# A change to a kernel

A Trainium2 kernel in raw Bass. Each change is traced through the code before it is run; then its result is given, and at the end why.

## The inputs

From the reference program:

~~~python
D_MODEL = 2048
BATCH = 1
SEQ = 256
DEPTH = 1
MLA_HEADS = 8
QK_NOPE = 128
QK_ROPE = 64
V_HEAD = 128
Q_LORA = 512
KV_LORA = 512
ROPE_THETA = 10000.0
Q_BLOCK = 128
GDN_HEADS = 8
GDN_DK = 128
GDN_DV = 128
CONV_WIDTH = 4
CHUNK = 64
GDN_QK = GDN_HEADS * GDN_DK
GDN_V = GDN_HEADS * GDN_DV
CONV_CH = 2 * GDN_QK + GDN_V
D_FF = ((8 * D_MODEL // 3 + 255) // 256) * 256
EPS = 1e-6
IN_SIZES = (Q_LORA, KV_LORA, QK_ROPE, GDN_QK, GDN_QK, GDN_V, GDN_V, GDN_HEADS, GDN_HEADS, 2 * D_MODEL)
IN_WIDTH = Q_LORA + KV_LORA + QK_ROPE + 2 * GDN_QK + 2 * GDN_V + 2 * GDN_HEADS + 2 * D_MODEL
GRID_W = 64
MIX_WIDTH = D_MODEL
CONV_WIDTH_2 = MIX_WIDTH // 2
NA_HEADS = 16
NA_HEAD_DIM = (MIX_WIDTH - CONV_WIDTH_2) // NA_HEADS
NA_WIDTH = NA_HEADS * NA_HEAD_DIM
CONV_KERNEL = 31
WIN_ROWS_MAX = 8
WIN_COLS = 16
D_FF_2 = 4 * D_MODEL
IN_COLS = 2 * CONV_WIDTH_2 + 3 * NA_WIDTH
RMS_EPS = 1e-6
LN_EPS = 1e-5
NEG_INF = -1e30
_drawn_inputs = setup_inputs
def setup_inputs(seed=0):
    out = dict(first_inputs(seed))
    for name, value in second_inputs(seed + 1).items():
        if name != "x":
            out[name + "_2"] = value
    return out
def setup_inputs(seed=0):
    import zlib
    import numpy as np
    out = dict(_drawn_inputs(seed))
    spreads = {}
    factors = {'b_ada': 4.874,
     'norm_mix': 8.0,
     'norm_ffn': 8.0,
     'q_a_norm': 8.0,
     'kv_a_norm': 8.0,
     'gdn_norm': 8.0,
     'b_dw_2': 4.215,
     'conv_ln_b_2': 7.949,
     'rpb_2': 8.0}
    for name, (base, spread) in spreads.items():
        noise = np.random.default_rng([zlib.crc32(name.encode()), seed]).standard_normal(out[name].shape)
        drawn = base * np.exp(spread * noise) if base else spread * noise
        out[name] = jnp.asarray(drawn.astype(out[name].dtype))
    for name, factor in factors.items():
        out[name] = (out[name] * factor).astype(out[name].dtype)
    return out
~~~

## The kernel

This version passes the check below. Parts that the changes do not touch are left out, as marked.

~~~python
import numpy as np
import concourse.bass as bass
from concourse import mybir
from contextlib import ExitStack
T = 256
NRAW, NHL = 5, 3
LAG, EVLAG, AHEAD = 3, 4, 2
N_TILES = 6864
N_ADA = 192
WOUT_ORDER = [8, 9, 10, 11, 12, 13, 14, 0, 1, 2, 3, 4, 5, 6, 7, 15]
GROUPS = 4
ERA = 17
HAND = 4
TAPS = 4
COLS = {}
_n = 0
# ... lines 17 to 23 stand in the diff
CONSTS = {}
_n = 0
for _name, _w in (("ident", 128), ("ones", 128), ("tri", 128), ("ch", 128), ("lm", 768), ("mm", 256), ("nm", 256),
# ... lines 27 to 29 left out
NCONST = _n
def const_array():
    a = np.zeros((128, NCONST), np.float32)
    def put(name, v):
        o, w = CONSTS[name]
        a[:, o:o + w] = v
# ... lines 36 to 60 left out
    def wait_ge(self, *signals):
        for s in signals:
            if s is None:
                continue
            if isinstance(s, list):
                self.wait_ge(*s)
            elif s[1] > self.passed.get(s[0], 0):
                self.e.wait_ge(self.sem[s[0]], s[1])
                self.passed[s[0]] = s[1]
class Walk:
    def __init__(self, mine):
        self.mine = mine
        self.count = {}
# ... lines 74 to 76 left out
    def do(self, step, sem, *a, n=1, **k):
        at = self.count.get(sem, 0)
        self.count[sem] = at + n
        if step in self.mine:
            self.mine[step](*a, **(dict(k, at=at) if n > 1 else k))
        return (sem, at + n)
    def load(self, step, sem, *a, **k):
        at = self.count.get(sem, 0)
        self.count[sem] = at + 16
        if step in self.mine:
# ... lines 87 to 93 stand in the diff
        self.busy.append(p)
        try:
            next(p[1])
# ... lines 97 to 110 left out
    def need(self, lst, i):
        while lst[i] is None:
            self.force()
        return lst[i]
# ... lines 115 to 118 left out
    def __init__(self, walk, items, free=None):
        self.walk, self.items = walk, items
        self.free = [free for _ in items]
        self.idle = list(range(len(items)))
    def get(self):
        while not self.idle:
            self.walk.force()
        i = self.idle.pop(0)
        return i, self.items[i], self.free[i]
    def release(self, i, *signals):
        self.free[i] = list(signals)
        assert i not in self.idle
        self.idle.append(i)
def run(gen):
    for _ in gen:
        pass
def whole(gen):
    while True:
        try:
            next(gen)
        except StopIteration as end:
            return end.value
def stagger(gens, width=3):
    active = []
    gens = list(gens)
    while gens or active:
        if gens and len(active) < width:
            active.append(gens.pop(0))
        for g in list(active):
            try:
                next(g)
            except StopIteration:
                active.remove(g)
# ... lines 152 to 158 stand in the diff
    f32r = mybir.dt.float32r
    i32 = mybir.dt.int32
# ... lines 161 to 163 left out
    add, sub, mult = ALU.add, ALU.subtract, ALU.mult
    ctx = ExitStack()
    with ctx:
        def sb(name, shape, dt=f32):
# ... lines 168 to 173 left out
        H2 = sb("H2", [128, 16, 512], f32r)
        GBT = nc.alloc_sbuf_tensor_at("GBT", [128, 16, 256], f32, offset=h2_at)
        CO = sb("CO", [128, NCOLS])
        CN = sb("CN", [128, NCONST])
        MOD = sb("MOD", [128, 96])
        SC = sb("SC", [128, 256])
# ... lines 180 to 188 left out
        BANK = [ctx.enter_context(nc.psum_tensor(f"BK{i}", [128, 512], f32)) for i in range(8)]
        S = {n: ctx.enter_context(nc.semaphore("s_" + n)) for n in SIGNALS + LOADS}
        def col(name, j=0, w=1):
            return CO[:, COLS[name][0] + j:COLS[name][0] + j + w]
        def cn(name, a=0, b=None):
            o, w = CONSTS[name]
            return CN[:, o + a:o + (w if b is None else b)]
# ... lines 196 to 220 left out
        R12, R1, ACC2 = B3[:, 0, :], B3[:, 1, :], B3[:, 2, :]
# ... lines 222 to 237 left out
        def sync(e):
            q = Engine(e, S)
            def load_cols():
                e.dma_start(CO[:, :], cols_d).then_inc(S["cols"], 16)
            def load_consts(a, b, free):
                q.wait_ge(free)
                e.dma_start(CN[:, a:b], consts_d[:, a:b]).then_inc(S["consts"], 16)
# ... lines 245 to 251 left out
            def load_ada(slot, i, split):
                q.wait_ge(split)
                e.dma_start(RAW[:, slot, :], wada[i]).then_inc(S[f"raw{slot}"], 16)
            def load_unit(slot, u, split):
                q.wait_ge(split)
                e.dma_start(RAW[:, slot, :], wst[u]).then_inc(S[f"raw{slot}"], 16)
            def load_bias(i, masked):
                q.wait_ge(masked)
                e.dma_start(BB[i % 4], bias_d[i]).then_inc(S[f"bias{i % 4}"], 16)
# ... lines 261 to 266 left out
        def tensor(e):
# ... lines 268 to 279 left out
            def mod_sum(bk, acc, summed, free, consts):
# ... lines 281 to 284 left out
            def stat_add(bk, t, first, last, square, free):
                q.wait_ge(square, free)
                e.matmul(bk[:, 0:256], cn("ones"), t, start=first, stop=last).then_inc(S["st_p"], 1)
            def stat_sum(bk, tail, squares, free):
                q.wait_ge(squares, free)
                r = e.matmul(bk[:, 0:256], cn("ones"), SQ[:, 0, :], start=True, stop=not tail)
# ... lines 291 to 296 stand in the diff
            def rope_turn(bk, src, ready, free):
                q.wait_ge(ready, free)
                e.matmul(bk[:, 0:256], cn("rot"), src, start=True, stop=True).then_inc(S["ev_p"], 1)
            def ba_turn(bk, ready, free):
# ... lines 301 to 304 left out
            def cumulate(bk, gates, free):
                q.wait_ge(gates, free)
                e.matmul(bk[:, 0:16], cn("tri"), GG, start=True, stop=True)
                e.matmul(bk[:, 16:32], cn("ch"), GG, start=True, stop=True).then_inc(S["l2_p"], 1)
            def row_sum(bk, n, t, first, last, square, free):
                q.wait_ge(square, free)
                e.matmul(bk[0:8, 0:256], cn("slide", 7 - n, 15 - n), t, start=first, stop=last).then_inc(S["l2_p"], 1)
# ... lines 312 to 316 left out
            def g_spread(bk, src, ready, free):
                q.wait_ge(ready, free)
                e.matmul(bk[:, :], cn("ones"), src, start=True, stop=True).then_inc(S["gd_p"], 1)
# ... lines 320 to 379 left out
            def conv_sum(bk, ready, free):
                q.wait_ge(ready, free)
                for j in range(8):
                    r = e.matmul(bk[:, 0:256], cn("ones"), CA[j], start=(j == 0), stop=(j == 7))
                r.then_inc(S["cv_p"], 1)
# ... lines 385 to 391 stand in the diff
                      conv_sum=conv_sum, conv_square_sum=conv_square_sum))
        def scalar(e):
            q = Engine(e, S)
            def c_sigmoid(cols):
                q.wait_ge(cols)
                e.activation(SC[:, 16:32], col("c", 0, 16), ACT.Sigmoid).then_inc(S["pre_a"], 1)
# ... lines 398 to 403 left out
            def split_hi(hi, src, bias, scale, ready, free):
                q.wait_ge(ready, free)
                if bias is not None:
                    e.activation(hi, src, ACT.Identity, bias=bias).then_inc(S["ev_a"], 1)
                else:
                    e.activation(hi, src, ACT.Copy, scale=1.0 if scale is None else scale).then_inc(S["ev_a"], 1)
            def tanh(dst, src, scale, ready, free=None):
                q.wait_ge(ready, free)
                e.activation(dst, src, ACT.Tanh, scale=scale).then_inc(S["ev_a"], 1)
            def sigmoid(dst, src, ready, free):
                q.wait_ge(ready, free)
                e.activation(dst, src, ACT.Sigmoid).then_inc(S["ev_a"], 1)
# ... lines 416 to 424 stand in the diff
                q.wait_ge(ready, before)
                e.activation(dst, src, ACT.Sin).then_inc(S["pre_a"], 1)
            def beta(ready):
                q.wait_ge(ready)
                e.activation(m28(BETA), BA_T.rearrange("p (m h) -> p m h", m=2)[:, :, 0:8], ACT.Sigmoid).then_inc(S["l2_a"], 1)
            def softplus(ready, at):
                q.wait_ge(ready)
                e.activation(SPE, SPE, ACT.Exp, scale=-1.0).then_inc(S["l2_a"], 1)
                q.wait_ge(("l2_a", at + 1))
                e.activation(SPE, SPE, ACT.Ln, bias=1.0).then_inc(S["l2_a"], 1)
                e.activation(EA, col("A_log", 0, 8), ACT.Exp).then_inc(S["l2_a"], 1)
            def gate_exp(ready, at):
# ... lines 437 to 439 left out
            def row_square(t, src, ready, free):
                q.wait_ge(ready, free)
                e.activation(t, src, ACT.Square).then_inc(S["l2_a"], 1)
            def soft_exp(p, c, ready):
                q.wait_ge(ready)
                e.activation(p, p, ACT.Exp, bias=SM[:, c:c + 1], accum_out=SM[:, c + 1:c + 2]).then_inc(S["at_a"], 1)
# ... lines 446 to 454 left out
            def conv_square(t, j, ready, free):
                q.wait_ge(ready, free)
                e.activation(t, CA[j], ACT.Square).then_inc(S["cv_a"], 1)
            def conv_tanh(y, t, ready, free):
# ... lines 459 to 465 stand in the diff
            def c_silu(ready, cols):
                q.wait_ge(ready, cols)
                e.tensor_tensor(SC[:, 0:16], SC[:, 16:32], col("c", 0, 16), mult).then_inc(S["pre_v"], 1)
            def halve(name, n, cols):
                q.wait_ge(cols)
                e.tensor_scalar(col(name, 0, n), col(name, 0, n), 0.5, None, mult).then_inc(S["pre_v"], 1)
            def norm_product(cols):
                q.wait_ge(cols)
                e.tensor_tensor(FP, col("final_norm", 0, 16), col("pre_mix", 0, 16), mult).then_inc(S["pre_v"], 1)
            def ada_first(acc, slot, raw, c, free):
                q.wait_ge(raw, c, free)
                e.tensor_scalar(acc, RAW[:, slot, :], SC[:, 0:1], None, mult).then_inc(S["ada"], 1)
            def ada_next(acc, slot, t, raw, before):
                q.wait_ge(raw, before)
                e.scalar_tensor_tensor(acc, RAW[:, slot, :], SC[:, t:t + 1], acc, mult, add).then_inc(S["ada"], 1)
# ... lines 481 to 483 left out
            def mod_add(o, bk, summed, cols):
                q.wait_ge(summed, cols)
                e.tensor_tensor(MOD[:, 8 * o:8 * o + 8], bk[:, 0:8], col("b_ada", 8 * o, 8), add).then_inc(S["mod_v"], 1)
            def mod_add2(g, bk, summed, cols):
                q.wait_ge(summed, cols)
                e.tensor_tensor(m2h(MOD[:, 0:32])[:, :, 4 * g:4 * g + 4], m2h(bk[:, 0:8]), m2h(col("b_ada", 0, 32))[:, :, 4 * g:4 * g + 4], add).then_inc(S["mod_v"], 1)
# ... lines 490 to 492 left out
            def angle(pos_in, consts, at):
# ... lines 494 to 496 left out
                e.tensor_scalar(F, F, cn("invf"), None, mult).then_inc(S["pre_v"], 1)
                q.wait_ge(("pre_v", at + 2))
                e.tensor_scalar(Q, F, float(1.0 / (2 * np.pi)), 12582912.0, mult, add).then_inc(S["pre_v"], 1)
# ... lines 500 to 507 left out
            def angle_cos(before, at):
# ... lines 509 to 511 left out
                e.tensor_scalar(Q, Q, -1.0, float(np.pi / 2), mult, add).then_inc(S["pre_v"], 1)
            def split_lo(lo, src, hi, bias, scale, ready):
                q.wait_ge(ready)
                if bias is not None:
                    e.scalar_tensor_tensor(lo, src, bias, hi.bitcast(f32), add, sub).then_inc(S["ev_v"], 1)
                elif scale is not None:
                    e.scalar_tensor_tensor(lo, src, scale, hi.bitcast(f32), mult, sub).then_inc(S["ev_v"], 1)
                else:
                    e.tensor_tensor(lo, src, hi.bitcast(f32), sub).then_inc(S["ev_v"], 1)
            def tensors(dst, a, b, op, ready, free=None):
                q.wait_ge(ready, free)
                e.tensor_tensor(dst, a, b, op).then_inc(S["ev_v"], 1)
# ... lines 524 to 541 stand in the diff
            def gain(scale, normname, a, b, mod, cols, free):
                q.wait_ge(mod, cols, free)
                e.scalar_tensor_tensor(SC[:, 32 + a:32 + b], MOD[:, 16 * scale + a:16 * scale + b], 1.0, col(normname, a, b - a), add, mult).then_inc(S["ad_v"], 1)
            def normed(t, j, gained, norm, x, free):
                q.wait_ge(gained, norm, x, free)
                e.scalar_tensor_tensor(t, X[:, j, :], SC[:, 32 + j:33 + j], RS[:, 0, :], mult, mult).then_inc(S["ad_v"], 1)
# ... lines 548 to 555 left out
            def taps(dst, t, o, ready, weights, at):
                q.wait_ge(ready, weights)
                e.tensor_scalar(dst, t, CO[:, o + 3:o + 4], None, mult).then_inc(S["ev_v"], 1)
                for s in (1, 2, 3):
                    q.wait_ge(("ev_v", at + s))
                    e.scalar_tensor_tensor(dst[:, s:256], t[:, 0:256 - s], CO[:, o + 3 - s:o + 4 - s], dst[:, s:256], mult, add).then_inc(S["ev_v"], 1)
# ... lines 562 to 564 left out
            def softplus_in(ready, at):
                q.wait_ge(ready)
                e.tensor_tensor(m28(SPX), BA_T.rearrange("p (m h) -> p m h", m=2)[:, :, 8:16], col("dt_bias", 0, 8).unsqueeze(1).broadcast_to([128, 2, 8]), add).then_inc(S["l2_v"], 1)
# ... lines 568 to 580 left out
            def beta_gate(grown, beta):
                q.wait_ge(grown, beta)
                e.tensor_tensor(BG, BG, BETA, mult).then_inc(S["l2_v"], 1)
            def unit_rows(bk, j, i, scale, spread):
                q.wait_ge(spread)
                e.scalar_tensor_tensor(B1[:, j, :], B1[:, j, :], scale, bk[:, 256 * i:256 * i + 256], mult, mult).then_inc(S["l2_v"], 1)
            def mla_mask(p, ps, qb, scores, free):
                q.wait_ge(scores, free)
                e.scalar_tensor_tensor(p, ps, 192.0 ** -0.5, cn("mm", 128 - 128 * qb, 256), mult, add).then_inc(S["at_v"], 1)
            def na_mask(p, ps, i, scores, bias, free):
                q.wait_ge(scores, bias, free)
                e.scalar_tensor_tensor(p, ps, 0.125, BB[i % 4], mult, add).then_inc(S["at_v"], 1)
            def soft_max(p, c, masked):
                q.wait_ge(masked)
                e.tensor_reduce(SM[:, c:c + 1], p, AX, ALU.max, negate=True).then_inc(S["at_v"], 1)
            def soft_scale(p, c, grown, at):
                q.wait_ge(grown)
                e.reciprocal(SM[:, c + 2:c + 3], SM[:, c + 1:c + 2]).then_inc(S["at_v"], 1)
                q.wait_ge(("at_v", at + 1))
                e.tensor_scalar(p, p, SM[:, c + 2:c + 3], None, mult).then_inc(S["at_v"], 1)
# ... lines 601 to 638 left out
            def pad_zero(free):
                q.wait_ge(free)
                e.memset(UP, 0.0).then_inc(S["cv_v"], 1)
            def conv_first(j, ready, free, weights):
                q.wait_ge(ready, free, weights)
                o = COLS["w_dw"][0] + 31 * j
                e.tensor_scalar(CA[j], UP[:, j, 0:256], CO[:, o:o + 1], col("b_dw", j), mult, add).then_inc(S["cv_v"], 1)
            def conv_tap(j, i, before):
                q.wait_ge(before)
                o = COLS["w_dw"][0] + 31 * j
                e.scalar_tensor_tensor(CA[j], UP[:, j, i:i + 256], CO[:, o + i:o + i + 1], CA[j], mult, add).then_inc(S["cv_v"], 1)
            def conv_mean(bk, summed, free):
                q.wait_ge(summed, free)
                e.tensor_scalar(MEAN, bk[:, 0:256], 1.0 / 1024, None, mult).then_inc(S["cv_v"], 1)
            def conv_center(j, mean, summed):
                q.wait_ge(mean, summed)
                e.tensor_tensor(CA[j], CA[j], MEAN, sub).then_inc(S["cv_v"], 1)
            def conv_norm(t, j, norm, free, at):
                q.wait_ge(norm, free)
                e.scalar_tensor_tensor(t, CA[j], col("ln_g", j), RS[:, 0, :], mult, mult).then_inc(S["cv_v"], 1)
                q.wait_ge(("cv_v", at + 1))
                e.tensor_scalar(t, t, col("ln_b", j), 0.5, add, mult).then_inc(S["cv_v"], 1)
            def conv_silu(t, y, grown):
                q.wait_ge(grown)
# ... lines 663 to 669 stand in the diff
                      g_zero=g_zero, g_columns=g_columns, g_decay=g_decay, g_lower=g_lower, g_product=g_product,
                      g_level0=g_level0, g_level=g_level, g_less=g_less, g_rows=g_rows, g_queries=g_queries, g_carry=g_carry,
                      pad_zero=pad_zero, conv_first=conv_first, conv_tap=conv_tap, conv_mean=conv_mean, conv_center=conv_center,
                      conv_norm=conv_norm, conv_silu=conv_silu))
        def gpsimd(e):
# ... lines 675 to 678 left out
            def scaled_square(j, x, free, before, at):
                q.wait_ge(x, free)
                sq = SQ[:, 1, :]
                e.tensor_scalar(sq, X[:, j, :], col("final_norm", j), None, mult).then_inc(S["st_g"], 1)
# ... lines 683 to 687 left out
            def bias_mask(i, loaded):
                q.wait_ge(loaded)
                e.tensor_tensor(BB[i % 4], BB[i % 4], cn("nm"), add).then_inc(S["at_g"], 1)
# ... lines 691 to 694 left out
        def walk(mine, log=None):
            w = Walk(mine)
            do, load, later, need, now = w.do, w.load, w.later, w.need, w.now
# ... lines 698 to 700 left out
            lbank = Ring(w, BANK[0:3])
            mbank = Ring(w, BANK[3:8])
            kinds = ["A"] * 16
            for g in range(GROUPS - 1):
                put = 0
                for i in range(ERA):
                    due = min(16, max(0, -(-16 * (i - 1) // (ERA - 5))))
                    kinds += ["L"] + ["A"] * (due - put)
                    put = due
            put = 16 * GROUPS
            late_at = len(kinds) - 16
            for i in range(ERA * (GROUPS - 1), N_TILES // 8):
                due = min(N_ADA, put if i < 80 else 64 + (i - 80) * 3 // 4 if i < 208 else 160 + (max(i, 220) - 220) * 5 // 8)
                kinds += ["L"] + ["A"] * max(0, due - put)
                put = max(put, due)
# ... lines 716 to 719 left out
            mod_tok = [None] * 12
# ... lines 721 to 739 left out
            def proc_next():
                s = st["proc"]
                slot = s % NRAW
                if kinds[s] == "A":
                    i = st["na"]
                    st["na"] += 1
                    j, t = divmod(i, 16)
                    acc = ACC[j % 2] if j < GROUPS else ACC[0]
                    if t == 0:
                        before = j - 2 if j < GROUPS else j - 1
                        k = do("ada_first", "ada", acc, slot, raw(s), c_tok, need(ada_pe, before) if before >= 0 else None)
                    else:
                        k = do("ada_next", "ada", acc, slot, t, raw(s), ("ada", w.count["ada"]))
                    raw_free[slot] = k
                    if t == 15:
                        def ev():
                            bi, bk, fr = mbank.get()
                            m = do("mod_sum", "mod_p", bk, acc, k, fr, tk_consts)
                            ada_pe[j] = m
                            yield
                            if j < GROUPS:
                                group_tok[j] = do("mod_add2", "mod_v", j, bk, m, tk_cols)
                                mbank.release(bi, group_tok[j])
                                yield
                                yield from adaln(0, 1, "norm_mix", group_tok[j], rs_tok[0], [tk_x] * 16, h_tok, range(4 * j, 4 * j + 4))
                            else:
                                mod_tok[j] = do("mod_add", "mod_v", j, bk, m, tk_cols)
                                mbank.release(bi, mod_tok[j])
                        later(ev(), 0 if j < GROUPS else 3, 1 if j < GROUPS else LAG)
                else:
                    u = st["nl"]
                    st["nl"] += 1
                    lo_tok[u] = do("lo", "lo", u, slot, hi_tok[u], unit_pe.get(u - NHL))
                    raw_free[slot] = lo_tok[u]
                st["proc"] += 1
                load_next()
# ... lines 776 to 778 left out
            def feed(u):
# ... lines 780 to 782 left out
                while st["proc"] <= lin_at[u]:
                    proc_next()
                v = len(hi_tok)
                if v <= u + 1 and v < len(lin_at) and st["load"] > lin_at[v] and (v < NHL or v - NHL in unit_pe):
                    hi_part(v)
            def blocks(H, toks, k0, wname, kbase, outs, order=None, wide=False):
# ... lines 789 to 795 stand in the diff
                    for g, (n, evac) in enumerate(outs):
                        own, bk, fr = banks[g]
# ... lines 798 to 831 left out
                v = do("tensors", "ev_v", dst, bk[:, 0:256], other, op, tok, list(free))
                own[0].release(own[1], v)
                return v
            def split(dst, j, src, tok, free=None, bias=None, scale=None):
                hi, lo = dst[:, j, 0:256], dst[:, j, 256:512]
                a = do("split_hi", "ev_a", hi, src, bias, scale, tok, free)
# ... lines 838 to 850 stand in the diff
                    self.first = True
                    self.done = None
                    self.tail = None
                    self.n = 0
                def square(self, src, tok, final=False):
# ... lines 856 to 863 left out
                    else:
                        p = self.n % 2
                        self.n += 1
                        k = do("square", "st_a", B3[:, 6 + p, :], src, tok, self.taken[p])
                        k = do("square_add", "st_g", p, k, self.before)
                        self.taken[p] = [k]
# ... lines 870 to 875 stand in the diff
                    yield
                    v = yield from rsqrt_steps(RS[:, 0, :] if y is None else y, RS[:, 1, :], bk[:, 0:256], 1.0 / n, eps, m, *waits)
                    mbank.release(bi, v)
                    return v
                def finish(self, *a, **k):
                    return whole(self.finish_steps(*a, **k))
            tk_cols = load("load_cols", "cols")
# ... lines 883 to 892 left out
            rs_tok, h_tok = [None], [None] * 16
            def adaln(shift, scale, normname, m, S_tok, xtoks, out, js, free=None):
                a, b = js[0], js[-1] + 1
                g = do("gain", "ad_v", scale, normname, a, b, m, tk_cols, free)
                def one(j):
                    i, t, fr = tv.get()
                    k = do("normed", "ad_v", t, j, g, S_tok, xtoks[j], fr)
                    yield
                    out[j] = yield from split(H1, j, t, k, free, bias=MOD[:, 16 * shift + j:16 * shift + j + 1])
                    tv.release(i, out[j])
                yield from stagger(one(j) for j in js)
# ... lines 904 to 906 left out
            for j in range(16):
                i, t, ft = te.get()
                a = do("square", "st_a", t, X[:, j, :], tk_x, ft)
                m = do("stat_add", "st_p", xbk, t, j == 0, j == 15, [a, tk_consts], xfr)
# ... lines 911 to 922 stand in the diff
            for _ in range(2):
                proc_next()
            feed(1)
            while h_tok[3] is None:
# ... lines 927 to 979 left out
            def rope(dst, src, tok):
                yield
                bi, bk, fr = mbank.get()
# ... lines 983 to 991 left out
            SQS = [Stats(x_stat), None]
            def ev_c(j):
                def f(bk, tok, own):
                    half, hk = half_of(j)
# ... lines 996 to 1016 left out
            def ev_kpe(bk, tok, own):
                half, hk = half_of(8)
# ... lines 1019 to 1024 left out
            def ev_qkv(j):
                def f(bk, tok, own):
                    half, hk = half_of(9 + j)
# ... lines 1028 to 1042 left out
            def ev_ba(bk, tok, own):
                half, hk = half_of(41)
                lin_tok["ba"] = combine(BA, bk, half, add, tok, own, hk, tk_cos)
                yield
            def scalars():
                bi, bk, fr = mbank.get()
# ... lines 1049 to 1058 left out
                bi, bk2, fr = mbank.get()
# ... lines 1060 to 1069 left out
            def l2norm(hg):
# ... lines 1071 to 1073 left out
                bi, bk, fr = mbank.get()
# ... lines 1075 to 1081 left out
                need(H2_tok, 7)
                while rs_busy[0]:
                    yield
# ... lines 1085 to 1090 stand in the diff
                    rs_used[0] = m
                    yield
                    for i in range(2):
# ... lines 1094 to 1123 left out
            def softmax_stages(scores, biasmask, keys, pv, pr, ptr):
                def s0(i):
                    bi, bk, fr = mbank.get()
# ... lines 1127 to 1136 left out
                def s2(i):
                    pi, p, _, a = mst[i]
                    mst[i] = [pi, p, do("soft_scale", "at_v", p, 3 * (i % 32), a, n=2)]
                def s2b(i):
                    pi, p, v = mst[i]
                    bi, bk, fr = mbank.get()
# ... lines 1143 to 1203 left out
            def mla_pv(i, t, a):
# ... lines 1205 to 1207 left out
                bi, bk, fr = av["b"]
# ... lines 1209 to 1217 left out
            def mla(i):
                h, qb = divmod(i, 2)
                nk, c = 128 * (qb + 1), 3 * i
                bi, bk, fr = mbank.get()
# ... lines 1222 to 1233 left out
                bi, bk, fr = mbank.get()
# ... lines 1235 to 1392 left out
            def onorm(hg):
                bi, bk, fr = mbank.get()
# ... lines 1395 to 1401 left out
                while rs_busy[0]:
                    yield
# ... lines 1404 to 1409 stand in the diff
                    yield
                    for i in range(2):
                        h = 4 * hg + n + i
                        o = B1[:, h, :]
                        on_tok[h] = do("scaled", "ev_v", o, o, col("gdn_norm"), bk[:, 256 * i:256 * i + 256], mult, mult, m, gn_tok)
# ... lines 1415 to 1422 left out
                v = do("tensors", "ev_v", o, o, Z[h], mult, on_tok[h], z_tok[h])
# ... lines 1424 to 1485 left out
                    v = do("tensors", "ev_v", t, t, YA[j], add, v, need(ya_tok, j))
# ... lines 1487 to 1493 left out
            x_tok = [None] * 16
            ST = Stats(SQS[1].done, *x_free)
# ... lines 1496 to 1514 left out
            ev = ev_res(2, ST, need(x2_tok, 0), False)
            run(blocks(H1, m_tok, 0, "w_o", 0, [(j, ev(j)) for j in range(5)]))
# ... lines 1517 to 1526 stand in the diff
                    f_tok = [None] * n
                    s0 = 0
# ... lines 1529 to 1548 left out
                    k = do("tensors", "ev_v", t, t, y, mult, a)
# ... lines 1550 to 1556 left out
                    v = do("tensors", "ev_v", t, t, gt, mult, k, gk)
# ... lines 1558 to 1563 left out
            def up1(i, s, f_tok):
                for o in up1_outs(i, s, f_tok):
                    yield from blocks(H1, h_tok, 0, "w_gate_up", 0, [o], wide=True)
# ... lines 1567 to 1573 stand in the diff
            acc2 = [None]
            def evd(ci, j):
                f = ev_res(5, ST if ci == 2 else None, None, True)(j)
                def go(bk, tok, own):
# ... lines 1578 to 1580 left out
                    acc2[0] = do("scaled_square", "st_g", j, x_tok[j], ST.before, acc2[0], n=3 if j else 2)
                    ST.before = ST.before + [acc2[0]]
                    yield
# ... lines 1584 to 1594 stand in the diff
                yield
                v = do("stat_product", "st_v", RS[:, 2, :], bk[:, 0:256], R1, [m, r1_tok])
                mbank.release(bi, v)
# ... lines 1598 to 1605 stand in the diff
            vt_r = Ring(w, [B2[:, 4 + i, :].rearrange("p (m n) -> p m n", m=2) for i in range(3)], b2_free)
            ptr = Ring(w, [B2[:, 7, :], B2[:, 8, :]], b2_free)
            pr = Ring(w, [B2[:, 9 + i, :] for i in range(4)], b2_free)
# ... lines 1609 to 1630 left out
            cat_tok = [None] * 16
            def conv_gen():
# ... lines 1633 to 1643 left out
                bi, bk, fr = mbank.get()
# ... lines 1645 to 1664 left out
                def one(j):
# ... lines 1666 to 1668 left out
                    b, y, fy = te.get()
                    a = do("conv_tanh", "cv_a", y, t, v, fy)
                    yield
# ... lines 1672 to 1678 stand in the diff
                    yield
            SY = Stats()
# ... lines 1681 to 1733 left out
            def na_pv(i, t, a):
# ... lines 1735 to 1737 left out
                bi, bk, fr = av["b"]
                vi, vt, vtok = need(HD, ("v", h // 2))
                m = do("na_values", "at_p", bk, qb, 64 * (h % 2), vt, t, a, vtok, fr if i % 4 == 0 else None)
                if i % 4 == 3:
# ... lines 1742 to 1748 stand in the diff
            def make2(j):
                for b, ev in ((16, e_r(qn_r, ("q", j))), (24, e_r(kn_r, ("k", j))), (32, e_v(("v", j)))):
# ... lines 1751 to 1770 left out
            later(drain())
# ... lines 1772 to 1774 left out
            ST = SY
            def ev_y(ci, j, final):
                def f(bk, tok, own):
# ... lines 1778 to 1788 left out
                        y_tok[j] = do("tensors", "ev_v", Y[j], Y[j], t, add, k, y_tok[j])
                        tv.release(i, y_tok[j])
                    if final:
                        ST.square(Y[j], y_tok[j], final=(j == 15))
                return f
            run(blocks(H2, cat_tok, 0, "w_out2", 0, [(j, ev_y(None, j, True)) for j in range(5)], WOUT_ORDER))
# ... lines 1795 to 1801 stand in the diff
                    k = do("scaled", "ev_v", Y[j], Y[j], col(name, j), RS[:, 0, :], mult, mult, rs_tok)
                    yield
                    x_tok[j] = do("tensors", "ev_v", X[:, j, :], X[:, j, :], Y[j], add, k, x_tok[j])
                    yield from then(j)
                return stagger(one(j) for j in range(16))
            SX = Stats(Sp.done)
            h1_free2 = ("tile", w.tile)
            h_tok = [None] * 16
            def to_mlp(j):
# ... lines 1811 to 1820 stand in the diff
                r_tok["rx"] = yield from SX.finish_steps(2048, 1e-6, x_tok[15])
                ST.before = [SX.done]
            later(norm_x(), 56)
# ... lines 1824 to 1829 left out
                    v = do("tensors", "ev_v", t, t, t, mult, v)
# ... lines 1831 to 1842 left out
            rs_tok = ST.finish(2048, 1e-6, now())
# ... lines 1844 to 1854 left out
def kernel(**inp):
# ... lines 1856 to 1858 left out
    I = {k: np.asarray(v) for k, v in inp.items()}
# ... lines 1860 to 1873 left out
    cols = np.zeros((128, NCOLS), np.float32)
    def put(name, v):
        o, w = COLS[name]
        cols[:, o:o + w] = v
# ... lines 1878 to 1889 left out
    put("post_mlp", feat(I["post_mlp_g_2"][0]))
    put("w_dw", I["w_dw_2"][0].reshape(31, 8, 128).transpose(2, 1, 0).reshape(128, 248))
    put("b_dw", feat(I["b_dw_2"][0]))
    put("ln_g", feat(I["conv_ln_g_2"][0]))
# ... lines 1894 to 1899 stand in the diff
    r = np.arange(4)
    c = np.arange(64)
    dr = r[None, :] - r[:, None] + 7
    dc = np.clip(c[None, :] - c[:, None], -15, 15) + 15
    bias = I["rpb_2"][0][:, dr[:, None, :, None], dc[None, :, None, :]].reshape(32, 128, 256)
# ... lines 1905 to 1922 left out
~~~

## The check

Each version is built for the chip and then run in the instruction-level simulator with its race detector on. The run must end, and the outputs must be finite and agree with the reference within bounds. A version can fail by a data race, a semaphore race, a deadlock, NaN or inf, wrong values, a read of memory that it has not written, or a refusal by the build. The simulator fills memory that was never written with NaN and refuses most reads of bytes that still belong to an earlier tile.

## Change 1, to the kernel above

~~~diff
--- before.py
+++ after.py
@@ -17,7 +17,7 @@
 for _name, _w in (("c", 16), ("b_ada", 96), ("norm_mix", 16), ("norm_ffn", 16), ("q_a_norm", 4), ("kv_a_norm", 4),
                   ("conv_w", 96), ("gdn_norm", 1), ("final_norm", 16), ("pre_mix", 16), ("post_mix", 16),
                   ("pre_mlp", 16), ("post_mlp", 16), ("w_dw", 248), ("b_dw", 8), ("ln_g", 8), ("ln_b", 8),
-                  ("A_log", 8), ("dt_bias", 8)):
+                  ("A_log", 8), ("dt_bias", 8), ("eps", 2)):
     COLS[_name] = (_n, _w)
     _n += _w
 NCOLS = _n
@@ -87,7 +87,7 @@
             self.mine[step](*a, **k)
         return (sem, at + 16)
     def now(self):
-        return [(s, n) for s, n in self.count.items()]
+        return [(s, n) for s, n in self.count.items() if s in SIGNALS]
     def later(self, gen, lag=0, gap=LAG):
         self.pending.append([self.tile + lag, gen, gap])
     def take(self, p):
@@ -152,7 +152,7 @@
         yield
 SIGNALS = ("tile", "hi", "lo", "ada", "mod_p", "mod_v", "pre_a", "pre_v", "ev_a", "ev_v", "ev_g", "ev_p",
            "st_a", "st_v", "st_g", "st_p", "ad_v", "l2_a", "l2_v", "l2_p", "gd_p", "gd_a", "gd_v", "at_p", "at_a",
-           "at_v", "at_g", "cv_a", "cv_v", "cv_p")
+           "at_v", "at_g", "cv_a", "cv_v", "cv_p", "spin")
 LOADS = tuple(f"raw{i}" for i in range(NRAW)) + tuple(f"bias{i}" for i in range(4)) + ("cols", "consts", "x", "pos", "x2", "out")
 def program(nc, xT, pos, cols_d, consts_d, wada, wst, bias_d, out, log):
     f32 = mybir.dt.float32
@@ -291,6 +291,11 @@
                 if tail:
                     r = e.matmul(bk[:, 0:256], cn("ones"), SQ[:, 1, :], start=False, stop=True)
                 r.then_inc(S["st_p"], 1)
+            def spin(bk, n, free):
+                q.wait_ge(free)
+                for i in range(n):
+                    r = e.matmul(bk[:, 0:256], cn("ones"), CN[:, 0:256], start=True, stop=True)
+                r.then_inc(S["spin"], 1)
             def acc2_sum(bk, squares, free):
                 q.wait_ge(squares, free)
                 e.matmul(bk[:, 0:256], cn("ones"), ACC2, start=True, stop=True).then_inc(S["st_p"], 1)
@@ -385,7 +390,7 @@
             def conv_square_sum(bk, j, t, square, free):
                 q.wait_ge(square, free)
                 e.matmul(bk[:, 0:256], cn("ones"), t, start=(j == 0), stop=(j == 7)).then_inc(S["cv_p"], 1)
-            walk(dict(tile=tile, mod_sum=mod_sum, stat_add=stat_add, stat_sum=stat_sum, acc2_sum=acc2_sum, rope_turn=rope_turn, ba_turn=ba_turn,
+            walk(dict(tile=tile, mod_sum=mod_sum, spin=spin, stat_add=stat_add, stat_sum=stat_sum, acc2_sum=acc2_sum, rope_turn=rope_turn, ba_turn=ba_turn,
                       cumulate=cumulate, row_sum=row_sum, spread=spread, g_spread=g_spread, g_heads=g_heads, g_turn=g_turn,
                       g_turn_mt=g_turn_mt, g_pair=g_pair, g_ws=g_ws, g_state=g_state, g_out=g_out, turn=turn,
                       mla_scores=mla_scores, mla_values=mla_values, na_scores=na_scores, na_values=na_values,
@@ -416,9 +421,12 @@
             def square(dst, src, ready, free):
                 q.wait_ge(ready, free)
                 e.activation(dst, src, ACT.Square).then_inc(S["st_a"], 1)
-            def rsqrt_log(y, t, ready, at):
+            def root_table(cols):
+                q.wait_ge(cols)
+                e.activation(SC[:, 255:256], col("eps"), ACT.Ln).then_inc(S["st_a"], 1)
+            def root_guess(y, src, scale, eps, ready, at):
                 q.wait_ge(ready)
-                e.activation(y, t, ACT.Ln).then_inc(S["st_a"], 1)
+                e.activation(y, src, ACT.Ln, scale=scale, bias=CO[0:y.shape[0], eps:eps + 1]).then_inc(S["st_a"], 1)
                 q.wait_ge(("st_a", at + 1))
                 e.activation(y, y, ACT.Exp, scale=-0.5).then_inc(S["st_a"], 1)
             def sine(dst, src, ready, before=None):
@@ -459,7 +467,7 @@
                 q.wait_ge(ready, free)
                 e.activation(y, t, ACT.Tanh).then_inc(S["cv_a"], 1)
             walk(dict(c_sigmoid=c_sigmoid, hi=hi, copy_sum=copy_sum, split_hi=split_hi, tanh=tanh, sigmoid=sigmoid, square=square,
-                      rsqrt_log=rsqrt_log, sine=sine, beta=beta, softplus=softplus, gate_exp=gate_exp, row_square=row_square,
+                      root_table=root_table, root_guess=root_guess, sine=sine, beta=beta, softplus=softplus, gate_exp=gate_exp, row_square=row_square,
                       soft_exp=soft_exp, turned=turned, g_exp=g_exp, g_copy=g_copy, conv_square=conv_square, conv_tanh=conv_tanh))
         def vector(e):
             q = Engine(e, S)
@@ -524,18 +532,16 @@
             def scaled(dst, a, scalar, b, op0, op1, ready, free=None):
                 q.wait_ge(ready, free)
                 e.scalar_tensor_tensor(dst, a, scalar, b, op0, op1).then_inc(S["ev_v"], 1)
-            def rsqrt_in(t, src, scale, eps, ready):
+            def root_half(t, src, scale, eps, ready):
                 q.wait_ge(ready)
-                e.tensor_scalar(t, src, scale, eps, mult, add).then_inc(S["st_v"], 1)
-            def rsqrt_out(y, t, guess, at):
-                q.wait_ge(guess)
+                e.tensor_scalar(t, src, -0.5 * scale, -0.5 * eps, mult, add).then_inc(S["st_v"], 1)
+            def root_out(y, t, half, guess, at):
+                q.wait_ge(half, guess)
                 e.tensor_tensor(t, t, y, mult).then_inc(S["st_v"], 1)
                 q.wait_ge(("st_v", at + 1))
                 e.tensor_tensor(t, t, y, mult).then_inc(S["st_v"], 1)
                 q.wait_ge(("st_v", at + 2))
-                e.tensor_scalar(t, t, -0.5, 1.5, mult, add).then_inc(S["st_v"], 1)
-                q.wait_ge(("st_v", at + 3))
-                e.tensor_tensor(y, y, t, mult).then_inc(S["st_v"], 1)
+                e.scalar_tensor_tensor(y, t, 1.5, y, add, mult).then_inc(S["st_v"], 1)
             def stat_product(dst, a, b, ready):
                 q.wait_ge(ready)
                 e.tensor_tensor(dst, a, b, mult).then_inc(S["st_v"], 1)
@@ -663,7 +669,7 @@
                 e.scalar_tensor_tensor(t, y, 1.0, t, add, mult).then_inc(S["cv_v"], 1)
             walk(dict(c_silu=c_silu, halve=halve, norm_product=norm_product, ada_first=ada_first, ada_next=ada_next, lo=lo, mod_add=mod_add, mod_add2=mod_add2, sum_halves=sum_halves,
                       angle=angle, angle_turn=angle_turn, angle_clip=angle_clip, angle_cos=angle_cos,
-                      split_lo=split_lo, tensors=tensors, scaled=scaled, rsqrt_in=rsqrt_in, rsqrt_out=rsqrt_out,
+                      split_lo=split_lo, tensors=tensors, scaled=scaled, root_half=root_half, root_out=root_out,
                       stat_product=stat_product, gain=gain, normed=normed, rope_cos=rope_cos, rope_sin=rope_sin, taps=taps,
                       ba_copy=ba_copy, softplus_in=softplus_in, decay_log=decay_log, cumulated=cumulated, beta_gate=beta_gate,
                       unit_rows=unit_rows, mla_mask=mla_mask, na_mask=na_mask, soft_max=soft_max, soft_scale=soft_scale,
@@ -789,7 +795,7 @@
                 ks = list(order or range(len(toks)))
                 banks = []
                 for g in range(len(outs)):
-                    ring = lbank if g < 3 else mbank
+                    ring = lbank if g < 3 and (lbank.idle or len(mbank.idle) < 3) else mbank
                     bi, bk, fr = ring.get()
                     banks.append(((ring, bi), bk, fr))
                 for c, k in enumerate(ks):
@@ -838,13 +844,13 @@
                 yield
                 return do("split_lo", "ev_v", lo, src, hi, bias, scale, a)
             def rsqrt_steps(y, t, src, scale, eps, *ready):
-                k = do("rsqrt_in", "st_v", t, src, scale, eps, list(ready))
-                yield
-                a = do("rsqrt_log", "st_a", y, t, k, n=2)
-                yield
-                return do("rsqrt_out", "st_v", y, t, a, n=4)
-            def rsqrt(*a):
-                return whole(rsqrt_steps(*a))
+                h = do("root_half", "st_v", t, src, scale, eps, list(ready))
+                a = do("root_guess", "st_a", y, src, scale, COLS["eps"][0] + (eps > 5e-6), list(ready), n=2)
+                yield
+                return do("root_out", "st_v", y, t, h, a, n=3)
+            def spin(n):
+                bi, bk, fr = mbank.get()
+                mbank.release(bi, do("spin", "spin", bk, n, fr))
             class Stats:
                 def __init__(self, *waits):
                     self.before = list(waits)
@@ -870,6 +876,8 @@
                     self.before = [k]
                     return k
                 def finish_steps(self, n, eps, *waits, y=None):
+                    do("root_table", "st_a", tk_cols)
+                    yield
                     bi, bk, fr = mbank.get()
                     m = do("stat_sum", "st_p", bk, self.tail is not None, self.before, fr)
                     self.done = m
@@ -911,12 +919,11 @@
                 te.release(i, m)
             for _ in range(6):
                 proc_next()
+            spin(12)
             fin = rsqrt_steps(RS[:, 0, :], RS[:, 1, :], xbk[:, 0:256], 1.0 / 2048, 1e-6, m)
             next(fin)
-            proc_next()
-            next(fin)
-            proc_next()
-            proc_next()
+            for _ in range(3):
+                proc_next()
             rs_tok[0] = whole(fin)
             mbank.release(xbi, rs_tok[0])
             x_stat = m
@@ -1085,6 +1092,7 @@
                 rs_busy[0] = True
                 r = yield from rsqrt_steps(RS[0:8, 0, :], RS[0:8, 1, :], bk[0:8, 0:256], 1.0, 1e-6, m, H2_tok[7], rs_used[0])
                 mbank.release(bi, r)
+                yield
                 for n in range(0, 8, 2):
                     bi, bk, fr = mbank.get()
                     m = do("spread", "l2_p", bk, n, r, fr)
@@ -1404,6 +1412,8 @@
                 rs_busy[0] = True
                 r = yield from rsqrt_steps(RS[0:8, 0, :], RS[0:8, 1, :], bk[0:8, 0:256], 1.0 / 128, 1e-6, m, rs_used[0])
                 mbank.release(bi, r)
+                yield
+                yield
                 for n in (0, 2):
                     bi, bk, fr = mbank.get()
                     m = rs_used[0] = do("spread", "l2_p", bk, n, r, fr)
@@ -1517,10 +1527,13 @@
             for j in range(5, 16):
                 run(block(H1, m_tok, 0, "w_o", 0, j, ev(j)))
             w.run_pending()
+            mid = now()
+            spin(4)
             rs_tok = ST.finish(2048, 1e-6)
+            spin(12)
             Sp = ST
             h_tok = [None] * 16
-            run(adaln(3, 4, "norm_ffn", [need(mod_tok, i) for i in (6, 7, 8, 9)], rs_tok, x_tok, h_tok, range(16), now()))
+            later(adaln(3, 4, "norm_ffn", [need(mod_tok, i) for i in (6, 7, 8, 9)], rs_tok, x_tok, h_tok, range(16), mid), 0, 1)
             def ffn(cuts, up, first, down_name, ev_down):
                 at = 0
                 for ci, n in enumerate(cuts):
@@ -1567,7 +1580,7 @@
             def first1(f_tok):
                 run(blocks(H1, h_tok, 0, "w_gate_up", 0, up1_outs(0, 0, f_tok) + up1_outs(1, 1, f_tok), wide=True))
                 return 2
-            h2_free = [now()]
+            h2_free = [mid]
             ST = Stats(Sp.done)
             fp_tok = do("norm_product", "pre_v", tk_cols)
             u_tok2 = [None] * 16
@@ -1584,11 +1597,11 @@
                     u_tok2[j] = yield from split(H1, j, X[:, j, :], x_tok[j], [fp_tok, h1_done[0]], scale=FP[:, j:j + 1])
                 return go
             ffn((15, 15, 14), up1, first1, "w_down", evd)
-            ffn_end = now()
+            h2_last = ("tile", w.tile)
             Sp = ST
             r_tok = {"r1": None, "r12": None}
             def norms2():
-                r1_tok = yield from Sp.finish_steps(2048, 1e-6, ffn_end, y=R1)
+                r1_tok = yield from Sp.finish_steps(2048, 1e-6, mid, y=R1)
                 r_tok["r1"] = r1_tok
                 bi, bk, fr = mbank.get()
                 m = do("acc2_sum", "st_p", bk, acc2[0], fr)
@@ -1598,8 +1611,8 @@
                 v = do("stat_product", "st_v", RS[:, 2, :], RS[:, 2, :], R1, v)
                 v = yield from rsqrt_steps(RS[:, 0, :], RS[:, 1, :], RS[:, 2, :], 1.0 / 2048, 1e-6, v)
                 r_tok["r12"] = do("stat_product", "st_v", R12, R1, RS[:, 0, :], v)
-            later(norms2(), 12)
-            b2_free = ffn_end
+            later(norms2(), 24)
+            b2_free = mid
             pad_tok = do("pad_zero", "cv_v", b2_free)
             qn_r = Ring(w, [B2[:, 0, :], B2[:, 1, :]], b2_free)
             kn_r = Ring(w, [B2[:, 2, :], B2[:, 3, :]], b2_free)
@@ -1672,7 +1685,7 @@
                     v = do("conv_silu", "cv_v", t, y, a)
                     te.release(b, v)
                     yield
-                    cat_tok[j] = yield from split(H2, j, t, v, b2_free)
+                    cat_tok[j] = yield from split(H2, j, t, v, h2_last)
                     tv.release(i, cat_tok[j])
                 for j in range(8):
                     later(one(j))
@@ -1742,7 +1755,7 @@
                     vt_r.release(vi, m)
                     j = 8 + h // 2
                     def outp():
-                        cat_tok[j] = yield from split(H2, j, bk[:, 0:256], m, b2_free)
+                        cat_tok[j] = yield from split(H2, j, bk[:, 0:256], m, h2_last)
                         mbank.release(bi, cat_tok[j])
                     later(outp())
                 return m
@@ -1795,7 +1808,10 @@
             for j in range(5, 16):
                 run(block(H2, cat_tok, 0, "w_out2", 0, j, ev_y(None, j, True)))
             w.run_pending()
-            rs_tok = ST.finish(2048, 1e-6, now())
+            y_end = now()
+            spin(4)
+            rs_tok = ST.finish(2048, 1e-6, y_end)
+            spin(12)
             Sp = ST
             def post(name, rs_tok, then):
                 def one(j):
@@ -1811,10 +1827,10 @@
                 SX.square(X[:, j, :], x_tok[j])
                 yield
                 h_tok[j] = yield from split(H1, j, X[:, j, :], x_tok[j], h1_free2, scale=col("pre_mlp", j))
-            run(post("post_mix", rs_tok, to_mlp))
+            later(post("post_mix", rs_tok, to_mlp), 0, 1)
             r_tok["rx"] = None
             y_free = []
-            h2_free = [now()]
+            h2_free = [y_end]
             ST = Stats()
             def norm_x():
                 need(h_tok, 15)
@@ -1894,6 +1910,7 @@
     put("ln_b", feat(I["conv_ln_b_2"][0]))
     put("A_log", np.broadcast_to(I["A_log"][0][None, :], (128, 8)))
     put("dt_bias", np.broadcast_to(I["dt_bias"][0][None, :], (128, 8)))
+    put("eps", np.array([[1e-6, 1e-5]], np.float32))
     wa = I["w_ada"][0].reshape(16, 128, 12, 1024)
     first = I["w_ada"][0][:, 0:4096].reshape(16, 128, 2, 4, 512).transpose(3, 0, 1, 2, 4).reshape(64, 128, 1024)
     wada = np.concatenate([first, wa[:, :, 4:12].transpose(2, 0, 1, 3).reshape(128, 128, 1024)])
~~~

### Trace

1. The hunks in order.
- COLS gains "eps", 2 columns, filled on the host with 1e-6 and 1e-5; CO grows by 8 bytes per partition.
- `now()` drops the LOADS semaphores.
- New semaphore "spin"; new TensorE step `spin` writes `bk[:, 0:256]` of an mbank bank from `cn("ones")` and `CN[:, 0:256]`.
- ScalarE: `rsqrt_log` is replaced by `root_table` (writes `SC[:, 255:256]`) and `root_guess` (reads `src`, bias from CO).
- VectorE: `root_half` and `root_out` (three increments of st_v).
- `blocks` may take an mbank bank for g < 3.
- `rsqrt_steps` is rewritten; walk-level `spin`; `finish_steps` starts with `root_table`.
- Prologue: `spin(12)`, one `next(fin)` fewer.
- Extra yields in `l2norm` and `onorm`.
- `mid`, `h2_last`, `y_end` replace `now()` and `ffn_end` as free tokens; `adaln` and `post` move to `later`; `norms2` lag 24.

2. The new `rsqrt_steps` issues two steps with the same wait list:
`h = do("root_half", "st_v", t, src, scale, eps, list(ready))`
`a = do("root_guess", "st_a", y, src, ..., list(ready), n=2)`.
`root_half` waits on `ready` and runs `e.tensor_scalar(t, src, ...)` on VectorE. `root_guess` waits on `ready` and runs `e.activation(y, src, ACT.Ln, ...)` on ScalarE. In the old chain only `rsqrt_in` read `src`; ScalarE read `t` in SBUF after waiting on `k`. That wait is gone with the removed lines.

3. Where `src` lies. In the prologue it is `xbk[:, 0:256]`, the matmul output of `stat_add`, hence PSUM, all 128 partitions. In `finish_steps` it is `bk[:, 0:256]` from `mbank.get()`, one of BANK[3:8]. In `l2norm` and `onorm` it is `bk[0:8, 0:256]`, quadrant 0. Only the second call in `norms2` passes SBUF, `RS[:, 2, :]`, where two readers are harmless.

4. First call by hand. Sixteen `stat_add` steps, j = 0 to 15, leave `m = ("st_p", p)` with p the count after j = 15. With v and a the counts of st_v and st_a before the call: VectorE waits st_p >= p, reads xbk, raises st_v to v+1. ScalarE waits st_p >= p, reads xbk, raises st_a to a+1, waits a+1, runs Exp, raises a+2. `root_out` waits st_v >= v+1 and st_a >= a+2.
Question: does any wait put one read of xbk after the other? ScalarE never waits on `h` before the Ln. VectorE waits on `a` only in `root_out`, after its own read. Both `do` calls stand before the `yield`, so no other step falls between them that could add an indirect wait: ScalarE knows only VectorE counts from before `root_half`, and VectorE knows only ScalarE counts from before `root_guess`.

5. The Trainium skill, page "PSUM — Partial Sum Buffer", states that two engines on one bank × quadrant at once raise a collision error, ScalarE read against VectorE read included, that colliding readers mostly get wrong data, and that PSUM is to be guarded by bank × quadrant. Both reads here cover the same bank, quadrants 0 to 3 and columns 0 to 255. The pair is unordered on every schedule: a PSUM bank conflict, repeated in every `finish_steps`, `l2norm` and `onorm` call.

6. Arithmetic. With s = scale·src + eps, `root_half` gives t = −0.5·s, `root_guess` gives y = exp(−0.5·ln s). `root_out` forms t·y·y = −0.5·s·y², then `(t + 1.5) * y`, which equals the old y·(1.5 − 0.5·s·y²). Increments: at+1, at+2, at+3 match `n=3`; `root_guess` has two, matching `n=2`. Bias column: offset + 0 for 1e-6, + 1 (True) for 1e-5; `CO[0:y.shape[0], ...]` gives 8 partitions for `RS[0:8, 0, :]`, matching the input. Values agree.

7. The eps read of CO by ScalarE. `root_guess` has no wait on cols; `c_sigmoid` has `q.wait_ge(cols)` on the same engine. Its place in the walk is among the lines left out. The columns themselves are written by `load_cols` over all of `CO[:, :]`.

8. Writes of `y` and `t`. ScalarE's write of `y` formerly followed VectorE's `rsqrt_in` by a wait, which also put it behind VectorE's earlier work. It now rests on `ready` alone. `ST.finish(2048, 1e-6)` after w_o passes only `m`; `m` follows the squares of the w_o results, and earlier readers of `RS[:, 0, :]` precede those through lines left out. `norms2`: the last call waits `v`, a st_v token after the first `root_out`, so its write of `RS[:, 1, :]` is ordered. In `norms2` the first call writes R1 = `B3[:, 1, :]` behind `m` and `mid` in place of `ffn_end`; who uses B3 during the FFN is not printed.

9. `root_table`. It waits on cols and writes `SC[:, 255:256]` on each `finish_steps`; no printed line reads that column. Successive writes are on ScalarE, with a `root_guess` wait on a later st_a count between calls that run one after another. Its increment is counted by `do` with n = 1, so st_a stays consistent. `col("eps")` is `[128, 1]`, matching the output.

10. `spin`. The prologue call follows `stat_add`, which waited `tk_consts`, and `mod_sum` takes consts too; `cn("ones")` and `CN[:, 0:256]` are "ident" and "ones", columns 0 to 255. `load_consts(a, b, free)` loads in ranges whose bounds are left out. The bank comes from `mbank.get()`, a bank other than xbk since xbi is still held, and the step waits `fr`. Each matmul has `start=True, stop=True`, 256 fp32 columns, inside one bank. The Trainium skill, page "TensorE: Matmul & The Clock Gate", states that matmuls complete in program order, so the increment on the last covers all n. The release token is ("spin", count): 1, then 2 to 5 for the later calls.

11. `blocks`. The ring is stored as `(ring, bi)` and released through `own[0].release(own[1], v)`, so a bank returns to the ring it came from, with its free token.

12. Deferred `adaln` and `post`. `h_tok` holds None until the generators run; how `blocks` obtains `toks[k]` is left out. `mid` and `y_end` are taken after `w.run_pending()`, so they cover all w_o and w_out2 tiles that read H1 and H2. `h2_last = ("tile", w.tile)` covers the last w_down reads of H2. `b2_free = mid` guards B2 and UP against first-layer users only; FFN use of B2 is not printed. `now()` without LOADS drops waits on DMA counts, whose need is not visible here. These all come later than the prologue.

13. Ranking. The double read of xbk by ScalarE and VectorE is unordered on every schedule and stands in the first normalisation, ahead of every loosened token of steps 8 and 12, which are only possible faults. The forecast is a data race in the form of a PSUM bank conflict at `root_half` against `root_guess`. A pass would need the detector to let two unordered PSUM reads from different engines through, on which the Trainium skill does not say.

Verdict before the run: it fails with a data race (chance of passing: 17 in 100).

### Result

The version failed with a data race.

~~~text
PsumBankConflict: PSUM bank conflict (core 0): Activation READ(BK3) and the earlier DVE READ(BK3) both use PSUM bank 3, partitions 0-31, and nothing orders them: the earlier instruction is DVE instruction #16 and engine Activation is only synchronized with DVE instructions through #0.
Prior Instruction I-6803 : DVE TensorScalarPtr wait:S[s_st_p]>=16 out=[dt.float32@RS_set+256:[[768, 128], [1, 256]]] in=[dt.float32@BK3_set:[[512, 128], [1, 256]], -0.000244140625, -0.0000005] op0=AluOpType.mult reverse0=False op1=AluOpType.add reverse1=False apply_transpose=False is_tensor_scalar_addr=False is_scalar_tensor_tensor=False is_tensor_tensor_scan=False negate_second_output=False  update:S[s_st_v]++1
Current Instruction I-2297 : ACT Activation wait:S[s_st_p]>=16 out=[dt.float32@RS_set:[[768, 128], [1, 256]]] in=[dt.float32@BK3_set:[[512, 128], [1, 256]], dt.float32@CO_set+617:[[619, 128], [1, 1]], 0.00048828125, 0] func=ActivationFunctionType.Ln  update:S[s_st_a]++1
~~~

## Trying a fix

Steps 2 to 5 of the trace found it. DVE #16, `root_half`, and Activation, `root_guess`, both read BK3 behind only `S[s_st_p]>=16`; Activation is synchronized with DVE only through #0. The `list(ready)` given to `root_guess` must become `h`, for every caller.

~~~diff
--- before.py
+++ after.py
@@ -846,5 +846,5 @@
             def rsqrt_steps(y, t, src, scale, eps, *ready):
                 h = do("root_half", "st_v", t, src, scale, eps, list(ready))
-                a = do("root_guess", "st_a", y, src, scale, COLS["eps"][0] + (eps > 5e-6), list(ready), n=2)
+                a = do("root_guess", "st_a", y, src, scale, COLS["eps"][0] + (eps > 5e-6), h, n=2)
                 yield
                 return do("root_out", "st_v", y, t, h, a, n=3)
~~~

`h` is raised when the VectorE read completes, and that read already waited on all of `ready`, so the ScalarE read and its write of `y` follow both. `root_out` waits for both before the bank is released. Counts stay one, two and three, and no cycle arises. The risk is a second fault hidden behind this early one: the loosened `mid` and `h2_last` tokens, the deferred generators, or repeated writes of `SC[:, 255:256]`. A pass is somewhat likelier than not. Chance of passing: 66 in 100.

The patched version passed the check.

The run confirms that waiting on `h` closes the reported conflict; the patched version was not run on a chip. It cures the fault and gives up the overlap of the Ln with `root_half`, also for the SBUF source `RS[:, 2, :]`, where two reads were harmless. "must become `h`, for every caller" is too strong: the order could be made the other way, with `root_half` waiting for the Ln, and two reads of an SBUF source need no order.

## Why change 1 failed

The rule that decides the case is in the Trainium skill, "PSUM — Partial Sum Buffer": two engines must not access one bank × quadrant at once, read against read included. In the original kernel only `rsqrt_in` read the bank, and ScalarE read `t` in SBUF after waiting on `k`. On a chip the harm comes where the reads overlap, which is likely, since one semaphore value releases both (not run).

The trace in hindsight. Steps 4 and 5 decided it, and they hold.

Step 3's "Only the second call in `norms2` passes SBUF" holds for printed calls; others may be left out. Steps 7, 8, 10 and 12 left doubts open on left-out lines. The patched version keeps the eps read, the loosened tokens `mid`, `h2_last` and `y_end`, the `spin` reads and the deferred generators, so they raise no failure in the simulator; that settles nothing about the chip. Step 8's other doubt, the write of `y` on `ready` alone, is not tested by the pass: the wait on `h` puts that write behind `root_half` again.

Step 13's doubt is settled: the detector refuses unordered reads of one PSUM bank × quadrant from two engines. The message reports only the first call; it does not show the conflict in later calls.

To carry over. When a serial chain is split so that ScalarE and VectorE both take the same input, check whether that input is in PSUM. If it is, one read must be ordered after the other's completion, by a direct wait or through other waits, since a shared wait on the matmul does not order the readers. The same holds for any two accesses, reads or writes, by different engines to one bank × quadrant, even at different columns.
